# A change to a kernel

A Trainium2 kernel in raw Bass. Each change is traced through the code before it is run; then its result is given, and at the end why.

## The inputs

From the reference program:

~~~python
D_MODEL = 1024
BATCH = 1
SEQ = 256
DEPTH = 1
BLOCK = 128
A_GROUPS = 4
A_GROUP_DIM = 128
A_WIDTH = A_GROUPS * A_GROUP_DIM
B_HEADS = 4
B_QK_DIM = 64
B_V_DIM = 2 * B_QK_DIM
B_QK_WIDTH = B_HEADS * 2 * B_QK_DIM
B_WIDTH = B_HEADS * B_V_DIM
C_HEADS = 8
C_HEAD_DIM = 64
C_WIDTH = C_HEADS * C_HEAD_DIM
N_BRANCHES = 3
GATE_WIDTH = N_BRANCHES * D_MODEL
IN_SPLITS = (A_WIDTH, A_WIDTH, B_QK_WIDTH, B_QK_WIDTH, B_WIDTH, C_WIDTH, C_WIDTH, C_WIDTH, GATE_WIDTH)
IN_WIDTH = 2 * A_WIDTH + 2 * B_QK_WIDTH + B_WIDTH + 3 * C_WIDTH + GATE_WIDTH
N_EXPERTS = 16
N_GROUPS = 4
EXPERTS_PER_GROUP = N_EXPERTS // N_GROUPS
TOP_K = 2
D_FF_EXPERT = 512
EPS = 1e-6
kernel_name = "hybrid_gated_gmlp_diffattn_stickbreak_groupmoe"
_drawn_inputs = setup_inputs
def setup_inputs(seed: int = 0) -> dict:
    key = jax.random.key(seed)
    ks = jax.random.split(key, 20)
    f32 = jnp.float32
    resid = (2 * DEPTH) ** -0.5
    nrm = lambda k, shape, s: jax.random.normal(k, shape, dtype=f32) * s
    return {
        "x": nrm(ks[0], (BATCH, SEQ, D_MODEL), 1.0),
        "norm_mix_gain": 1.0 + nrm(ks[1], (DEPTH, D_MODEL), 0.02),
        "w_in": nrm(ks[2], (DEPTH, D_MODEL, IN_WIDTH), D_MODEL ** -0.5),
        "gmlp_w_s": nrm(ks[3], (DEPTH, A_GROUPS, BLOCK, BLOCK), BLOCK ** -0.5),
        "gmlp_b_s": 1.0 + nrm(ks[4], (DEPTH, A_GROUPS, BLOCK), 0.02),
        "gmlp_v_gain": 1.0 + nrm(ks[5], (DEPTH, A_WIDTH), 0.02),
        "diff_lambda": nrm(ks[6], (DEPTH, 4, B_QK_DIM), 0.1),
        "diff_subln_gain": 1.0 + nrm(ks[7], (DEPTH, B_V_DIM), 0.02),
        "w_up_a": nrm(ks[8], (DEPTH, A_WIDTH, D_MODEL), A_WIDTH ** -0.5),
        "w_up_b": nrm(ks[9], (DEPTH, B_WIDTH, D_MODEL), B_WIDTH ** -0.5),
        "w_up_c": nrm(ks[10], (DEPTH, C_WIDTH, D_MODEL), C_WIDTH ** -0.5),
        "w_out": nrm(ks[11], (DEPTH, D_MODEL, D_MODEL), D_MODEL ** -0.5 * resid),
        "norm_ffn_gain": 1.0 + nrm(ks[12], (DEPTH, D_MODEL), 0.02),
        "router_w": nrm(ks[13], (D_MODEL, N_EXPERTS), D_MODEL ** -0.5),
        "router_bias": nrm(ks[14], (N_EXPERTS,), 0.01),
        "moe_w1": nrm(ks[15], (DEPTH, N_EXPERTS, D_MODEL, D_FF_EXPERT), D_MODEL ** -0.5),
        "moe_w3": nrm(ks[16], (DEPTH, N_EXPERTS, D_MODEL, D_FF_EXPERT), D_MODEL ** -0.5),
        "moe_w2": nrm(ks[17], (DEPTH, N_EXPERTS, D_FF_EXPERT, D_MODEL), D_FF_EXPERT ** -0.5 * resid),
        "final_gain": 1.0 + nrm(ks[18], (D_MODEL,), 0.02),
    }
def setup_inputs(seed=0):
    import zlib
    import numpy as np
    out = dict(_drawn_inputs(seed))
    spreads = {}
    factors = {'norm_mix_gain': 2.781,
     'gmlp_b_s': 19.294,
     'gmlp_v_gain': 27.903,
     'final_gain': 24.51,
     'diff_lambda': 5.671,
     'diff_subln_gain': 64.0,
     'norm_ffn_gain': 8.0,
     'router_bias': 4.012}
    for name, (base, spread) in spreads.items():
        noise = np.random.default_rng([zlib.crc32(name.encode()), seed]).standard_normal(out[name].shape)
        drawn = base * np.exp(spread * noise) if base else spread * noise
        out[name] = __import__('jax').numpy.asarray(drawn.astype(out[name].dtype))
    for name, factor in factors.items():
        out[name] = (out[name] * factor).astype(out[name].dtype)
    return out
~~~

## The kernel

This version passes the check below. Parts that the changes do not touch are left out, as marked.

~~~python
from contextlib import ExitStack
import concourse.bass as bass
import concourse.mybir as mybir
F32 = mybir.dt.float32
F32R = mybir.dt.float32r
I32 = mybir.dt.int32
ALU = mybir.AluOpType
ACT = mybir.ActivationFunctionType
AX = mybir.AxisListType
P = 128
EPS = 1e-6
LAMBDA_INIT = 0.8 - 0.6
MASKED = -1e30
def trunk(nc, x, norm_mix_gain, w_in, gmlp_w_s, gmlp_b_s, gmlp_v_gain, diff_lambda, diff_subln_gain,
          w_up_a, w_up_b, w_up_c, w_out, norm_ffn_gain, router_w, router_bias,
          moe_w1, moe_w3, moe_w2, final_gain, out):
    T, D = x.shape[1], x.shape[2]
    TT, KD = T // P, D // P
# ... lines 19 to 40 left out
    CW = 512
# ... lines 42 to 53 left out
    HALF = CW // 2
# ... lines 55 to 58 left out
    assert D // CW == 2 and F == CW and E == 16 and T == ROWS and NGR * EG == E
# ... lines 60 to 98 left out
    with ExitStack() as ctx:
        def sb(name, shape, dt=F32):
            return ctx.enter_context(nc.sbuf_tensor(name, shape, dt))
        def sem(name):
            return ctx.enter_context(nc.semaphore(name))
        base = (nc.sbuf_base + 31) // 32 * 32
        ring_slab = sb("ring_slab", [P, RING * 4096 + 8192 + 4 * D + 2 * AW])
        SLOT = 4096 * 4
# ... lines 107 to 112 left out
        x_hi = at("x_hi", [P, KD, T], shared + 2 * SLOT)
        x_lo = at("x_lo", [P, KD, T], shared + 2 * SLOT + SLOT // 2)
# ... lines 115 to 117 left out
        WORK = RING * SLOT
# ... lines 119 to 122 left out
        merged_hi = at("merged_hi", [P, KD, T], WORK)
        merged_lo = at("merged_lo", [P, KD, T], WORK + 4 * 2048)
        H, X2, V = WORK + 4 * 8192, WORK + 4 * (8192 + TT * D), WORK + 4 * (8192 + 2 * TT * D)
        h_sb = at("h_sb", [P, TT, D], H, F32)
        xn = at("xn", [P, TT, D], X2, F32)
        v_gain = at("v_gain", [P, AW], V, F32)
        wsT = at("wsT", [P, NG, P], V + 4 * AW, F32)
        h_hi = at("h_hi", [P, TT, D], WORK + 4 * 4096)
        h_lo = at("h_lo", [P, TT, D], WORK + 4 * 6144)
        ye_hi = at("ye_hi", [P, 2, CW], H)
        ye_lo = at("ye_lo", [P, 2, CW], H + 4 * D)
        sel = at("sel", [P, TT, ROWS], V)
        selT = at("selT", [P, 2, T], V + 4 * AW)
        work = at("work", [P, 8192], WORK, F32)
        qbT = work[:, 0:1024].rearrange("p (h t) -> p h t", t=T)
        kbT = work[:, 1024:2048].rearrange("p (h t) -> p h t", t=T)
        vb = work[:, 2048:3072].rearrange("p (a n) -> p a n", a=TT)
        qcT = work[:, 3072:4096].rearrange("p (h t) -> p h t", t=T)
        kcT = work[:, 4096:5120].rearrange("p (h t) -> p h t", t=T)
        vc = work[:, 5120:6144].rearrange("p (a n) -> p a n", a=TT)
        va = work[:, 6144:7168].rearrange("p (a n) -> p a n", a=TT)
        uT = work[:, 7168:8192].rearrange("p (g t) -> p g t", t=T)
        hT = xn[:, :, :].rearrange("p a n -> p (a n)").rearrange("p (k t) -> p k t", t=T)
        xgT = work[:, 0:2048].rearrange("p (k j) -> p k j", j=ROWS)
        silu = work[:, 2048:2048 + F]
        he = work[:, 2560:2560 + F]
        heT = work[:, 3072:3584].rearrange("p (f j) -> p f j", j=P)
        same = work[:, 3584:4096]
        rs_diag = work[:, 2048:2304].rearrange("p (a t) -> p a t", t=P)
        w_diag = same.rearrange("p (c t) -> p c t", t=P)
        late = xn[:, :, :].rearrange("p a n -> p (a n)")
        slot_rows = late[:, 0:2 * T]
# ... lines 155 to 161 stand in the diff
        b_row = sb("b_row", [1, NG * P])
        rw = sb("rw", [P, KD, E])
        ffn_gain = sb("ffn_gain", [P, KD])
        block_gain = sb("block_gain", [P, KD])
        rbias = sb("rbias", [P, E])
        ident = sb("ident", [P, P])
        ones = sb("ones", [P, P])
        from_here = sb("from_here", [P, P])
        before = sb("before", [P, P])
# ... lines 171 to 178 left out
        gate = sb("gate", [P, TT, CW])
# ... lines 180 to 192 left out
        bank = ctx.enter_context(nc.psum_tensor("bank", [P, 8, 512], F32))
        PJ, UP, SC, TR, OV = 0, 2, 4, 6, 7
# ... lines 195 to 197 left out
        ld_x = [sem(f"ld_x{a}") for a in range(TT)]
        ld_gain, ld_small, ld_ws, ld_final, first_half = (
            sem(n) for n in ("ld_gain", "ld_small", "ld_ws", "ld_final", "first_half"))
        consts_pool, consts_dve = sem("consts_pool"), sem("consts_dve")
        ident_ready, rw_scaled = sem("ident_ready"), sem("rw_scaled")
        pool_step = sem("pool_step")
# ... lines 204 to 210 stand in the diff
        w_hi_first, w_hi_ready, w_lo_ready = sem("w_hi_first"), sem("w_hi_ready"), sem("w_lo_ready")
        y_hi_done = {name: sem("y_hi_done_" + name) for name in "BCA"}
        y_lo_done = {name: sem("y_lo_done_" + name) for name in "BCA"}
        proj_done = sem("proj_done")
        pj_taken = [sem("pj_taken0"), sem("pj_taken1")]
# ... lines 216 to 243 left out
        def full_at(i):
            return slot_full[i % MIX_RING], 16 * (i // MIX_RING + 1)
        def unit_at(q):
            return (first_half, 16) if q == 0 else full_at(unit_chunk(q)[0])
# ... lines 248 to 254 left out
        def hi_at(q):
            return (w_hi_first, 1) if q == 0 else (w_hi_ready, q)
        def part_of(tensor, q):
            c, how, h = unit_chunk(q)
            chunk = tensor[:, c % MIX_RING, :].rearrange("p (k n) -> p k n", k=4 if how == "up" else KD)
# ... lines 260 to 263 left out
        def raw(q):
            return part_of(ring, q)
        def lo(q):
            return part_of(ring_lo, q)
        def hi(q):
            return w_hi[q % HI_RING][:, :].rearrange("p (k n) -> p k n", k=raw(q).shape[1])
        SS, MS, RS, NRS = 0, 8, 16, 20
        LAMP, LAME, NLAM = 24, 26, 28
        NMAX, SUM, COEF = 32, 40, 48
# ... lines 273 to 278 stand in the diff
            return (PJ, UP) if s % 2 == 0 else (SC, TR)
        def out_bank(n):
            return UP if n == 0 else SC
        def turn_bank(a):
            return TR if a == 0 else PJ
# ... lines 284 to 288 left out
        def bank_view(c, half):
            b = bank[:, PJ + half, :]
# ... lines 291 to 296 left out
        def block_order(tensor, n, a):
            q = CW // KD
            return tensor[:, a, :].rearrange("p (k q) -> p q k", k=KD)[:, n * q:(n + 1) * q, :]
        def row_order(n, a):
            return h_sb[:, a, n * CW:(n + 1) * CW].rearrange("p (q k) -> p q k", k=KD)
        def z_banks(y):
            return (7, 6) if y else (6, 7)
        block = ctx.enter_context(nc.Block())
        @block.sync
# ... lines 306 to 312 stand in the diff
                    for e in range(2):
                        sp.dma_start(ring[:, slots[e], part],
                                     matrix[0, idx[e]].rearrange("(p k) n -> p (k n)", p=P)[:, part])\
                          .then_inc(landed[b], 16)
            for i in range(NC):
                if i >= MIX_RING:
                    sp.wait_ge(*unit_read(last_unit[i - MIX_RING]))
                dst = ring[:, i % MIX_RING, :].rearrange("p (k n) -> p k n", k=chunks[i].shape[1])
                if i == 0:
                    sp.dma_start(dst[:, :, 0:HALF], chunks[i][:, :, 0:HALF]).then_inc(first_half, 16)
                    sp.dma_start(dst[:, :, HALF:CW], chunks[i][:, :, HALF:CW]).then_inc(slot_full[0], 16)
                else:
                    sp.dma_start(dst, chunks[i]).then_inc(slot_full[i % MIX_RING], 16)
            def mixer_left(j):
# ... lines 327 to 332 left out
                sp.wait_ge(*unit_read(last))
# ... lines 334 to 338 left out
            def experts(rows, m):
                return [sp.value_load(plan[0:1, row, bass.ds(m, 1)], min_val=0, max_val=E - 1) for row in rows]
            sp.wait_ge(planned, 1)
            last = sp.value_load(plan[0:1, ROUNDS_ROW, 1:2], min_val=MAIN - 1, max_val=ROUNDS - 2)
            with sp.Fori(0, last) as m:
                this_y, next_x, next_y = experts((YA, YB), m), experts((XA, XB), m + 1), experts((YA, YB), m + 1)
                sp.wait_ge(w1_done, 2 * m + 1)
                load(W1_SLOTS[0], moe_w1, next_x, w1_in[0])
                sp.wait_ge(w3_done, 2 * m + 1)
                load(W3_SLOTS, moe_w3, this_y, w3_in)
                sp.wait_ge(y_done, 4 * m + 2)
                load(W2_SLOTS, moe_w2, this_y, w2_in)
                sp.wait_ge(w1_done, 2 * m + 2)
                load(W1_SLOTS[1], moe_w1, next_y, w1_in[1])
                sp.wait_ge(w3_done, 2 * m + 2)
                load(W3_SLOTS, moe_w3, next_x, w3_in)
                sp.wait_ge(y_done, 4 * m + 4)
                load(W2_SLOTS, moe_w2, next_x, w2_in)
            this_y = experts((YA, YB), last)
            sp.wait_ge(w3_done, 2 * last + 1)
            load(W3_SLOTS, moe_w3, this_y, w3_in)
            sp.wait_ge(y_done, 4 * last + 2)
            load(W2_SLOTS, moe_w2, this_y, w2_in)
            for a in range(TT):
                sp.wait_ge(rows_ready, a + 1)
                sp.dma_start(out[0, a * P:(a + 1) * P, :], xn[:, a, :]).then_inc(stored, 16)
            sp.wait_ge(stored, 16 * TT)
        @block.gpsimd
        def _(pool):
            pool.memset(ident[:, :], 0.0).then_inc(pool_step, 1)
            pool.wait_ge(pool_step, 1)
            pool.affine_select(out=ident[:, :], in_=ident[:, :], compare_op=ALU.not_equal, fill=1.0, base=0,
                               pattern=[[-1, P]], channel_multiplier=1).then_inc(ident_ready, 1)
            pool.memset(ones[:, :], 1.0).then_inc(pool_step, 1)
# ... lines 373 to 377 left out
            pool.affine_select(out=from_here[:, :], in_=ones[:, :], compare_op=ALU.is_ge, fill=0.0, base=0,
                               pattern=[[-1, P]], channel_multiplier=1).then_inc(consts_pool, 1)
            pool.affine_select(out=before[:, :], in_=ones[:, :], compare_op=ALU.is_gt, fill=0.0, base=0,
# ... lines 381 to 386 left out
            pool.affine_select(out=b_bias[:, :, 0:P], in_=b_bias[:, :, 0:P], compare_op=ALU.is_ge, fill=MASKED,
                               base=0, pattern=[[0, BH], [-1, P]], channel_multiplier=1)\
                .then_inc(bias_masked, 1)
            pool.affine_select(out=b_bias[:, :, P:W3], in_=b_bias[:, :, P:W3], compare_op=ALU.is_ge, fill=MASKED,
                               base=P, pattern=[[0, BH], [-1, 2 * P]], channel_multiplier=1)\
# ... lines 392 to 398 stand in the diff
                     (b_row[:, :], gmlp_b_s[0:1].rearrange("a g t -> a (g t)")),
                     (rw[:, :, :], router_w.rearrange("(k p) e -> p k e", p=P)),
                     (rbias[:, :], rows(router_bias))]
            for dst, src in small:
                pool.dma_start(dst, src).then_inc(ld_small, 16)
# ... lines 404 to 411 left out
            pool.tensor_tensor(rw[:, :, :], rw[:, :, :], ffn_gain[:, :].unsqueeze(2).to_broadcast([P, KD, E]),
                               ALU.mult).then_inc(rw_scaled, 1)
        @block.scalar
        def _(act):
            def square_sum(src, dst, width):
                act.activation(scratch_of(width), src, ACT.Square, accum_out=dst).then_inc(act_stat, 1)
            def scratch_of(width):
                return scratch[:, 0:width]
            def sqrt(dst, src, need):
# ... lines 421 to 437 stand in the diff
                act.wait_ge(*unit_at(q))
                if q >= HI_RING:
                    act.wait_ge(*unit_read(q - HI_RING))
# ... lines 441 to 446 stand in the diff
                    return
                act.wait_ge(proj_done, 2 * c + 1)
                act.activation(proj_dst(c, 0), bank_view(c, 0), ACT.Copy).then_inc(pj_taken[0], 1)
            def b_scores(h):
                q = h % 2
                act.wait_ge(b_max, h + 1)
                for m in range(2):
                    for blk, (lo, hi) in enumerate(((0, P), (P, W3))):
                        act.activation(prob[:, 2 * q + m, lo:hi], prob[:, 2 * q + m, lo:hi], ACT.Exp,
                                       bias=col(NMAX + 4 * q + 2 * blk + m),
                                       accum_out=col(SUM + 4 * q + 2 * blk + m)).then_inc(b_exp, 1)
                if h == 0:
                    act.wait_ge(dve_stat, 4)
                    act.activation(col(LAME, 2), col(LAMP, 2), ACT.Exp).then_inc(act_stat, 1)
            def b_turn(h):
# ... lines 462 to 464 left out
                act.activation(diffT[:, h % 2, :], bank[:, TR, 0:W3], ACT.Copy).then_inc(b_turn_taken, 1)
# ... lines 466 to 472 left out
            def b_norm(_):
                act.preload_act_table_set("sqrt_and_others")
                sqrt(col(RSB, TT * BH), col(MSB, TT * BH), 6)
                act.preload_act_table_set("natural_log_exp_and_others")
            def b_done(_):
                act.wait_ge(consts_dve, 5)
                for i, b in enumerate((TR, PJ)):
                    act.wait_ge(b_nturned, i + 1)
                    act.activation(y_hi["B"][:, 2 * i:2 * i + 2, :], bank[:, b, :].rearrange("p (h t) -> p h t", t=T),
                                   ACT.Copy, scale=sub_gain_scaled).then_inc(y_hi_done["B"], 1)
            def c_keep(h):
# ... lines 484 to 489 left out
                act.activation(w, w, ACT.Exp, scale=-1.0).then_inc(c_abs, 1)
# ... lines 491 to 495 left out
            def c_values(h):
                if h % 2:
# ... lines 498 to 501 left out
                    act.activation(y_hi["C"][:, t, :], bank[:, OV, (t % 2) * T:(t % 2 + 1) * T],
                                   ACT.Copy).then_inc(y_hi_done["C"], 1)
            def a_gelu_(_):
# ... lines 505 to 511 left out
                for a in range(TT):
                    if a:
                        act.wait_ge(act_stat, 6)
                    act.activation(mix_scratch, va[:, a, :], ACT.Square,
                                   accum_out=col(SSV + a)).then_inc(act_stat, 1)
                act.preload_act_table_set("sqrt_and_others")
            def a_norm(_):
                sqrt(col(RSV, TT), col(MSV, TT), 8)
                act.preload_act_table_set("sigmoid_and_others")
# ... lines 521 to 530 left out
            def ups(s):
                split_hi(set_unit(s, 2) + 3)
                if s == 1:
                    act.wait_ge(a_ready, TT)
                    act.activation(y_hi["A"][:, :, :], uT[:, :, :], ACT.Copy).then_inc(y_hi_done["A"], 1)
            def high_rows(n, a):
                act.wait_ge(h_ready, TT * n + a + 1)
                act.activation(block_order(h_hi, n, a), row_order(n, a), ACT.Copy).then_inc(h_hi_done, 1)
# ... lines 539 to 543 left out
            def merged_turn(h):
                for a in range(TT):
                    act.wait_ge(merged_turned, 2 * h + a + 1)
                    act.activation(merged_hi[:, 4 * h:4 * h + 4, a * P:(a + 1) * P],
                                   bank[:, PJ + a, :].rearrange("p (k t) -> p k t", t=P), ACT.Copy)\
# ... lines 549 to 556 left out
            def turned_rows(a):
                act.wait_ge(turned2, 2 * a + 1)
                act.activation(hT[:, 0:4, a * P:(a + 1) * P], bank[:, turn_bank(a), :].rearrange("p (k t) -> p k t", t=P),
                               ACT.Copy).then_inc(turn2_a, 1)
            act.preload_act_table_set("sqrt_and_others")
            for a in range(TT):
                act.wait_ge(h_ready, 3 + a)
                act.wait_ge(act_stat, 8 + a)
                act.activation(junk, h_sb[:, a, :], ACT.Square, accum_out=col(SS + a)).then_inc(act_stat, 1)
# ... lines 566 to 568 left out
            sqrt(col(RS, TT), col(MS, TT), 10)
            act.preload_act_table_set("natural_log_exp_and_others")
# ... lines 571 to 573 left out
            for a in range(TT):
                act.activation(rt[:, 0, a * E:(a + 1) * E], bank[:, SC, a * E:(a + 1) * E], ACT.Exp,
                               scale=col(NRS + a)).then_inc(aff_exp, 1)
            act.wait_ge(rs_rows_done, 1)
            act.activation(col_rows[:, 1, :].rearrange("p (c t) -> p c t", c=2),
                           bank[:, 6, 0:T].unsqueeze(1).to_broadcast([P, 2, T]), ACT.Copy).then_inc(rs_rows_ready, 1)
            act.preload_act_table_set("silu_and_others")
            def gathered_rows(b, k, count):
                act.wait_ge(filled, count)
                for i in range(2):
                    ins = act.activation(xgT[:, k + i, :], bank[:, b, i * ROWS:(i + 1) * ROWS], ACT.Copy,
                                         scale=block_gain[:, k + i:k + i + 1])
                ins.then_inc(xg_a, 1)
            def high_y(count, b, z):
                act.wait_ge(y_done, count)
                act.activation(ye_hi[:, b, :], bank[:, z, :], ACT.Copy).then_inc(ye_a, 1)
            def expert_pass(m, y, first=False):
# ... lines 591 to 594 left out
                else:
                    act.wait_ge(cols_done, 1)
                    act.activation(col(COLS, 4), bank[:, 4, 0:4], ACT.Copy).then_inc(cols_ready, 2)
                act.wait_ge(w1_done, n + 1)
                act.wait_ge(cols_ready, n + 1)
                act.activation(silu, bank[:, z1, :], ACT.Silu, scale=col(COLS + 2 * y + 1)).then_inc(silu_ready, 1)
# ... lines 601 to 603 left out
                elif first:
                    act.wait_ge(slot_rows_done, 1)
                    act.activation(slot_rows, bank[:, 4, :], ACT.Copy).then_inc(slot_rows_ready, 1)
                act.wait_ge(he_turned, n + 1)
                act.activation(heT[:, :, :], bank[:, z1, :].rearrange("p (f j) -> p f j", j=P),
                               ACT.Copy).then_inc(heT_ready, 1)
# ... lines 610 to 622 left out
            act.preload_act_table_set("sqrt_and_others")
            act.wait_ge(finished, 1)
            act.wait_ge(act_stat, 11)
            for a in range(TT):
                if a:
                    act.wait_ge(act_stat, 11 + a)
                act.activation(gate[:, :, :], bank[:, a:4:2, :], ACT.Square,
                               accum_out=col(SS + a)).then_inc(act_stat, 1)
            for a in range(TT):
                sqrt(col(RS + a), col(MS + a), 12 + 2 * a)
        @block.vector
        def _(dve):
# ... lines 635 to 639 left out
            def mean_inverse(dst, src, width):
                stat(dve.tensor_scalar(dst, src, 1.0 / width, EPS, ALU.mult, ALU.add))
                stat(dve.reciprocal(dst, dst))
            def split_lo(q):
                if q >= NU:
                    return
                dve.wait_ge(*hi_at(q))
                dve.tensor_tensor(lo(q), raw(q), hi(q).bitcast(F32), ALU.subtract).then_inc(w_lo_ready, 1)
            dve.wait_ge(pool_step, 6)
            dve.tensor_copy(dist, dist_i).then_inc(consts_dve, 1)
            dve.tensor_copy(iota[:, :], iota_i[:, :]).then_inc(consts_dve, 1)
# ... lines 651 to 656 stand in the diff
            dve.memset(cap_e[:, 0:FIRST], float(J))
            thirds = LEFT // 4
            for i, (rows, first) in enumerate(((3 * STRIP, ROWS + P), (J, ROWS), (J, ROWS + J),
                                               (STRIP, ROWS + P + 3 * STRIP))):
                part = slice(i * thirds, (i + 1) * thirds)
                dve.memset(cap_r[:, part], float(rows))
                dve.tensor_scalar(base_r[:, part], iota[:, 0:thirds], float(ROWS), float(first - 1), ALU.mult, ALU.add)
            dve.memset(plan_f[:, :, :], 0.0)
            dve.memset(sums[:, :, :], 0.0).then_inc(consts_dve, 1)
# ... lines 666 to 688 stand in the diff
            def proj(c, half):
                split_lo(2 * c + half + 2)
                by_rows = PROJ[c] in BY_ROWS
                for b in range(2):
                    if (half if by_rows else b == half) and (b or PROJ[c] in (UA, VA)):
                        dve.wait_ge(proj_done, 2 * c + b + 1)
                        dve.tensor_copy(proj_dst(c, b), bank_view(c, b)).then_inc(pj_taken[b], 1)
            def b_scores(h):
# ... lines 697 to 701 left out
                for m in range(2):
                    dve.scalar_tensor_tensor(out=prob[:, 2 * q + m, :], in0=bank[:, SC + m, 0:W3], scalar=B_SCALE,
                                             in1=b_bias[:, h, :], op0=ALU.mult, op1=ALU.add).then_inc(b_comb, 1)
                dve.wait_ge(b_comb, 7 * h + 2)
                for blk, (lo, hi) in enumerate(((0, P), (P, W3))):
                    dve.tensor_reduce(col(NMAX + 4 * q + 2 * blk, 2), p2[:, :, lo:hi], AX.X, ALU.max)\
# ... lines 708 to 711 left out
            def b_combine(h):
                q = h % 2
                if h == 0:
# ... lines 715 to 720 left out
                    dve.wait_ge(act_stat, 4)
                    dve.scalar_tensor_tensor(out=col(NLAM), in0=col(LAME + 1), scalar=-LAMBDA_INIT, in1=col(LAME),
                                             op0=ALU.add, op1=ALU.subtract).then_inc(consts_dve, 1)
# ... lines 724 to 727 left out
                dve.reciprocal(col(COEF + 4 * q, 4), col(SUM + 4 * q, 4)).then_inc(b_comb, 1)
# ... lines 729 to 734 left out
                for blk, (lo, hi) in enumerate(((0, P), (P, W3))):
                    ins = dve.tensor_scalar(prob[:, 2 * q + 1, lo:hi], prob[:, 2 * q + 1, lo:hi],
# ... lines 737 to 739 left out
                for blk, (lo, hi) in enumerate(((0, P), (P, W3))):
                    ins = dve.scalar_tensor_tensor(out=diff[:, q, lo:hi], in0=prob[:, 2 * q, lo:hi],
                                                   scalar=col(COEF + 4 * q + 2 * blk), in1=prob[:, 2 * q + 1, lo:hi],
# ... lines 743 to 748 left out
            def b_norm(_):
                dve.wait_ge(b_ov_a, TT * BH)
                mean_inverse(col(MSB, TT * BH), col(SSB, TT * BH), P)
                dve.wait_ge(act_stat, 5)
                dve.wait_ge(b_ov_d, BH)
                o8 = o_b[:, :, :, :].rearrange("p a h n -> p (a h) n")
                dve.tensor_tensor(o8, o8, col(RSB, TT * BH).unsqueeze(2).to_broadcast([P, TT * BH, P]), ALU.mult)\
                   .then_inc(b_normed, 1)
            def b_done(_):
                for i, b in enumerate((TR, PJ)):
                    dve.wait_ge(y_hi_done["B"], i + 1)
                    dve.scalar_tensor_tensor(out=y_lo["B"][:, 2 * i:2 * i + 2, :],
                                             in0=bank[:, b, :].rearrange("p (h t) -> p h t", t=T),
                                             scalar=sub_gain_scaled, in1=y_hi["B"][:, 2 * i:2 * i + 2, :].bitcast(F32),
                                             op0=ALU.mult, op1=ALU.subtract).then_inc(y_lo_done["B"], 1)
            def c_scores(h):
# ... lines 765 to 769 left out
                dve.scalar_tensor_tensor(out=prob[:, h % 4, :], in0=bank[:, SC + h % 2, 0:W3], scalar=C_SCALE,
# ... lines 771 to 776 left out
            def c_logits(h):
                dve.wait_ge(c_summed, h + 1)
                dve.tensor_tensor(prob[:, h % 4, :], prob[:, h % 4, :], bank[:, UP + h % 2, 0:W3],
                                  ALU.subtract).then_inc(c_lo, 1)
            def c_values(h):
                if h % 2:
                    t = h // 2
                    dve.wait_ge(y_hi_done["C"], t + 1)
                    dve.tensor_tensor(y_lo["C"][:, t, :], bank[:, OV, (t % 2) * T:(t % 2 + 1) * T],
                                      y_hi["C"][:, t, :].bitcast(F32), ALU.subtract).then_inc(y_lo_done["C"], 1)
            def a_norm(_):
                dve.wait_ge(act_stat, 7)
                mean_inverse(col(MSV, TT), col(SSV, TT), AW)
                dve.wait_ge(act_stat, 8)
# ... lines 791 to 802 left out
            def ups(s):
                split_lo(set_unit(s, 2) + 2)
                if s == 2:
                    dve.wait_ge(y_hi_done["A"], 1)
                    dve.tensor_tensor(y_lo["A"][:, :, :], uT[:, :, :], y_hi["A"][:, :, :].bitcast(F32),
                                      ALU.subtract).then_inc(y_lo_done["A"], 1)
# ... lines 809 to 822 left out
            def merged_turn(h):
                for a in range(TT):
                    dve.wait_ge(merged_hi_ready, 2 * h + a + 1)
                    dve.tensor_tensor(merged_lo[:, 4 * h:4 * h + 4, a * P:(a + 1) * P],
                                      bank[:, PJ + a, :].rearrange("p (k t) -> p k t", t=P),
                                      merged_hi[:, 4 * h:4 * h + 4, a * P:(a + 1) * P].bitcast(F32),
                                      ALU.subtract).then_inc(merged_lo_ready, 1)
            def low_rows(n, a):
                dve.wait_ge(h_hi_done, TT * n + a + 1)
                dve.tensor_tensor(block_order(h_lo, n, a), row_order(n, a),
                                  block_order(h_hi, n, a).bitcast(F32), ALU.subtract).then_inc(h_lo_done, 1)
# ... lines 834 to 858 left out
            dve.wait_ge(act_stat, 10)
            mean_inverse(col(MS, TT), col(SS, TT), D)
            turned_rows(1)
            dve.wait_ge(act_stat, 11)
            dve.tensor_scalar(col(NRS, TT), col(RS, TT), -1.0, None, ALU.mult).then_inc(nrs_ready, 1)
            dve.tensor_tensor(rs_diag, ident[:, :].unsqueeze(1).to_broadcast([P, TT, P]),
                              col(RS, TT).unsqueeze(2).to_broadcast([P, TT, P]), ALU.mult).then_inc(rs_diag_ready, 1)
# ... lines 866 to 934 left out
            dve.tensor_copy(counts, bank[:, SC + 1, 0:E]).then_inc(counts_taken, 1)
# ... lines 936 to 1000 left out
            tt(r(8), r(6), r(7), ALU.subtract)
            step(dve.scalar_tensor_tensor(out=r(9), in0=r(4), scalar=1.0, in1=r(8), op0=ALU.min, op1=ALU.mult))
            tt(r(10), r(7), r(9), ALU.add)
            def of_choice(dst, value):
                tt(rt[:, 11:13, :], first_two, value.unsqueeze(1).to_broadcast([P, 2, TT * E]), ALU.mult)
                step(dve.tensor_reduce(dst.rearrange("p (c a) -> p c a", c=2),
                                       rt[:, 11:13, :].rearrange("p c (a e) -> p c a e", e=E), AX.X, ALU.add))
            def spread(diag, columns, ready):
                dve.tensor_tensor(diag, ident[:, :].unsqueeze(1).to_broadcast([P, 4, P]),
                                  columns.unsqueeze(2).to_broadcast([P, 4, P]), ALU.mult).then_inc(ready, 1)
# ... lines 1011 to 1014 left out
            tt(gates2, gates2, col(RS, TT).unsqueeze(1).to_broadcast([P, 2, TT]), ALU.mult)
# ... lines 1016 to 1028 left out
            def pass_rows(steps, y, columns):
# ... lines 1030 to 1038 left out
                dve.tensor_tensor(weighed, same.unsqueeze(1).to_broadcast([P, 2, 2 * T]), col_rows,
# ... lines 1040 to 1042 left out
            def gathered_rows(k, count):
                dve.wait_ge(filled, count)
                dve.tensor_tensor(xgT[:, k:k + 2, :], bank[:, 4, :].rearrange("p (k j) -> p k j", j=ROWS),
                                  block_gain[:, k:k + 2].unsqueeze(2).to_broadcast([P, 2, ROWS]),
                                  ALU.mult).then_inc(xg_d, 1)
            def low_y(count, b, z):
                dve.wait_ge(ye_a, count)
                dve.tensor_tensor(ye_lo[:, b, :], bank[:, z, :], ye_hi[:, b, :].bitcast(F32),
                                  ALU.subtract).then_inc(ye_d, 1)
# ... lines 1052 to 1092 left out
            for a in range(TT):
                dve.wait_ge(act_stat, 12 + a)
                mean_inverse(col(MS + a), col(SS + a), D)
            dve.wait_ge(ld_final, 16)
            for a in range(TT):
                dve.wait_ge(act_stat, 14 + a)
                dve.scalar_tensor_tensor(out=xn[:, a, :].rearrange("p (b n) -> p b n", b=2), in0=bank[:, a:4:2, :],
                                         scalar=col(RS + a), in1=gain[:, :].rearrange("p (b n) -> p b n", b=2),
                                         op0=ALU.mult, op1=ALU.mult).then_inc(rows_ready, 1)
# ... lines 1102 to 1135 stand in the diff
                return ins
            def standing_rows(b, q, s_hi, s_lo, k0, first, last, done=None):
                for a in range(TT):
                    rows = slice(a * P, (a + 1) * P)
                    for part, (w, sp) in enumerate(((hi(q), s_hi), (hi(q), s_lo), (lo(q), s_hi))):
                        if part == 2 and a == 0:
                            pe.wait_ge(w_lo_ready, q + 1)
                        for k in range(4):
                            ins = pe.matmul(bank[:, b + a, :], sp[:, k0 + k, rows], w[:, k, :],
                                            start=(first and part + k == 0), stop=(last and part == 2 and k == 3))
                    if done is not None:
                        ins.then_inc(done, 1)
            def proj(c, half):
                q = 2 * c + half
                pe.wait_ge(*hi_at(q))
                if PROJ[c] in BY_ROWS:
# ... lines 1152 to 1154 left out
                    standing_rows(PJ, q, x_hi, x_lo, 4 * half, half == 0, half == 1, proj_done if half else None)
# ... lines 1156 to 1160 left out
                standing_w(bank[:, PJ + half, :], q).then_inc(proj_done, 1)
            def b_scores(h):
# ... lines 1163 to 1167 left out
                for block in range(TT):
                    for m in range(2):
                        rows = slice(m * BQ, (m + 1) * BQ)
                        if block == 0:
                            pe.matmul(bank[:, SC + m, 0:P], qbT[rows, h, 0:P], kbT[rows, h, 0:P], start=True, stop=True)
                        else:
                            ins = pe.matmul(bank[:, SC + m, P:W3], qbT[rows, h, P:T], kbT[rows, h, :],
                                            start=True, stop=True)
                ins.then_inc(b_scored, 1)
            def b_turn(h):
# ... lines 1178 to 1182 left out
                for i in range(3):
                    ins = pe.transpose(bank[:, TR, i * P:(i + 1) * P], diff[:, h % 2, i * P:(i + 1) * P], ident[:, :])
# ... lines 1185 to 1197 left out
            def b_done(_):
# ... lines 1199 to 1201 left out
                for b, first in ((TR, 0), (PJ, 2)):
                    for i in range(4):
                        h, a = first + i // 2, i % 2
                        ins = pe.transpose(bank[:, b, i * P:(i + 1) * P], o_b[:, a, h, :], ident[:, :])
                    ins.then_inc(b_nturned, 1)
            def c_scores(h):
# ... lines 1208 to 1216 left out
                for block in range(TT):
                    for m in range(2):
                        rows = slice(m * CD, (m + 1) * CD)
                        if block == 0:
                            pe.matmul(bank[:, SC + m, 0:T], kcT[rows, t, 0:P], qcT[rows, t, :], start=True, stop=True)
                        else:
                            pe.matmul(bank[:, SC + m, T:W3], kcT[rows, t, P:T], qcT[rows, t, P:T],
                                      start=True, stop=True).then_inc(c_scored, 1)
            def c_sums(h):
# ... lines 1226 to 1230 left out
                w, b = diff[:, h % 2, :], bank[:, UP + h % 2, :]
                pe.matmul(b[:, 0:W3], from_here[:, :], w, start=True, stop=False, skip_group_check=True)
                pe.matmul(b[:, P:T], ones[:, :], w[:, T:W3], start=False, stop=True, skip_group_check=True)\
# ... lines 1234 to 1453 left out
            pe.matmul(bank[:, 4, 0:P], ident[:, :], ident[:, :], start=True, stop=True).then_inc(finished, 1)
# ... lines 1455 to 1471 left out
~~~

## The check

Each version is built for the chip and then run in the instruction-level simulator with its race detector on. The run must end, and the outputs must be finite and agree with the reference within bounds. A version can fail by a data race, a semaphore race, a deadlock, NaN or inf, wrong values, a read of memory that it has not written, or a refusal by the build. The simulator fills memory that was never written with NaN and refuses most reads of bytes that still belong to an earlier tile. The race detector takes semaphore waits and drains, with what follows from them, as order. Queue order serves between TensorE's matmuls and transposes, except in the row-tile case below; on another engine it does not order a compute instruction's write after an earlier compute instruction's read, whatever the distance. It also counts as data races, when nothing orders them, two engines on one PSUM bank and 32-partition quadrant, reads included; two matmuls from different row tiles of one tiling mode into one bank and quadrant; and two Pool instructions in which different Q7 cores both read or both write the same 16 partitions, the cores being counted from each operand's start partition. A wait on an engine's compute instruction covers its earlier compute instructions. Most reads of SBUF or PSUM bytes last written under another tensor's name are refused, padding included.

## Change 1, to the kernel above

~~~diff
--- before.py
+++ after.py
@@ -155,7 +155,8 @@
         col_rows = late[:, 2 * T:6 * T].rearrange("p (i t) -> p i t", i=2)
         scratch = work[:, 4096:5120]
         gated_up = scratch.rearrange("p (a n) -> p a n", a=TT)
-        gain_row = work[0:1, 0:D]
+        gain_rows = work[0:KD, 0:P]
+        rs_diags = xn[:, :, 0:P]
         gain = sb("gain", [P, D])
         sub_gain = sb("sub_gain", [P, 1])
         lam_in = sb("lam_in", [P, 4, BQ])
@@ -204,7 +205,8 @@
         ws_masked = sem("ws_masked")
         bias_scaled, bias_masked = sem("bias_scaled"), sem("bias_masked")
         act_stat, dve_stat = sem("act_stat"), sem("dve_stat")
-        gain_spread, xn_ready = sem("gain_spread"), sem("xn_ready")
+        head_mean, head_rs, head_diag = sem("head_mean"), sem("head_rs"), sem("head_diag")
+        gain_turned, gain_ready = sem("gain_turned"), sem("gain_ready")
         turned = sem("turned")
         turn_taken_a, turn_taken_d = sem("turn_taken_a"), sem("turn_taken_d")
         ws_turned, wsT_ready = sem("ws_turned"), sem("wsT_ready")
@@ -273,6 +275,7 @@
         SSB, MSB, RSB = 56, 64, 72
         SSV, MSV, RSV = 80, 82, 84
         COLS, SLOTS, SLOT0, GATES = 100, 104, 108, 110
+        MIX_GAIN = 116
         def col(c, n=1):
             return st[:, c:c + n]
         def set_banks(s):
@@ -306,7 +309,7 @@
         def _(sp):
             for a in range(TT):
                 sp.dma_start(h_sb[:, a, :], x[0, a * P:(a + 1) * P, :]).then_inc(ld_x[a], 16)
-            sp.dma_start(gain_row, norm_mix_gain).then_inc(ld_gain, 16)
+            sp.dma_start(gain_rows, norm_mix_gain.rearrange("a (k p) -> (a k) p", p=P)).then_inc(ld_gain, 16)
             def load(slots, matrix, idx, landed):
                 for b in range(2):
                     part = slice(b * 2048, (b + 1) * 2048)
@@ -392,7 +395,7 @@
                 .then_inc(bias_masked, 1)
             def rows(ap):
                 return ap.partition_broadcast(P)
-            pool.wait_ge(first_half, 16)
+            pool.wait_ge(*full_at(1))
             pool.dma_start(ws, gmlp_w_s[0].rearrange("g t s -> t g s")).then_inc(ld_ws, 16)
             small = [(lam_in[:, :, :], rows(diff_lambda[0])), (v_gain[:, :], rows(gmlp_v_gain[0])),
                      (sub_gain[:, :], diff_subln_gain[0].rearrange("(p a) -> p a", a=1)),
@@ -421,17 +424,19 @@
                 act.wait_ge(dve_stat, need)
                 act.activation(dst, src, ACT.Sqrt).then_inc(act_stat, 1)
             act.preload_act_table_set("sqrt_and_others")
-            for a in range(TT):
-                act.wait_ge(ld_x[a], 16)
-                if a:
-                    act.wait_ge(act_stat, a)
-                square_sum(h_sb[:, a, :], col(SS + a), D)
-            sqrt(col(RS, TT), col(MS, TT), 2)
-            for g in range(4):
-                act.wait_ge(turned, g + 1)
-                act.activation(x_hi[:, 2 * g:2 * g + 2, :], bank[:, SC + g, :].rearrange("p (k t) -> p k t", t=T),
-                               ACT.Copy).then_inc(turn_taken_a, 1)
-            act.preload_act_table_set("natural_log_exp_and_others")
+            act.wait_ge(ld_x[0], 16)
+            square_sum(h_sb[:, 0, :], col(SS), D)
+            act.wait_ge(head_mean, 2)
+            act.activation(col(RS), col(MS), ACT.Sqrt).then_inc(head_rs, 1)
+            act.wait_ge(ld_x[1], 16)
+            act.wait_ge(act_stat, 1)
+            square_sum(h_sb[:, 1, :], col(SS + 1), D)
+            sqrt(col(RS + 1), col(MS + 1), 2)
+            act.wait_ge(gain_ready, 1)
+            for k in range(KD):
+                act.wait_ge(turned, k + 1)
+                act.activation(x_hi[:, k, :], bank[:, SC + k // 2, k % 2 * T:(k % 2 + 1) * T], ACT.Copy,
+                               scale=col(MIX_GAIN + k)).then_inc(turn_taken_a, 1)
             def split_hi(q):
                 if q >= NU:
                     return
@@ -441,6 +446,7 @@
                 act.activation(hi(q), raw(q), ACT.Copy).then_inc(w_hi_ready, 1)
             for q in (1, 2):
                 split_hi(q)
+            act.preload_act_table_set("natural_log_exp_and_others")
             def proj(c, half):
                 split_hi(2 * c + half + 3)
                 if half != (PROJ[c] in BY_ROWS) or PROJ[c] in (UA, VA):
@@ -651,6 +657,28 @@
             dve.wait_ge(consts_dve, 2)
             for h in range(BH):
                 dve.tensor_scalar(b_bias[:, h, :], dist, -SLOPES[h], None, ALU.mult).then_inc(bias_scaled, 1)
+            dve.wait_ge(act_stat, 1)
+            dve.tensor_scalar(col(MS), col(SS), 1.0 / D, EPS, ALU.mult, ALU.add).then_inc(head_mean, 1)
+            dve.wait_ge(head_mean, 1)
+            dve.reciprocal(col(MS), col(MS)).then_inc(head_mean, 1)
+            dve.wait_ge(ident_ready, 1)
+            dve.wait_ge(head_rs, 1)
+            dve.tensor_scalar(rs_diags[:, 0, :], ident[:, :], col(RS), None, ALU.mult).then_inc(head_diag, 1)
+            dve.wait_ge(gain_turned, 1)
+            dve.tensor_copy(col(MIX_GAIN, KD), bank[:, UP, 0:KD]).then_inc(gain_ready, 1)
+            dve.wait_ge(act_stat, 2)
+            mean_inverse(col(MS + 1), col(SS + 1), D)
+            dve.wait_ge(act_stat, 3)
+            dve.tensor_scalar(rs_diags[:, 1, :], ident[:, :], col(RS + 1), None, ALU.mult).then_inc(head_diag, 1)
+            dve.wait_ge(*unit_at(0))
+            dve.tensor_copy(hi(0), raw(0)).then_inc(w_hi_first, 1)
+            for k in range(KD):
+                dve.wait_ge(turn_taken_a, k + 1)
+                dve.scalar_tensor_tensor(out=x_lo[:, k, :], in0=bank[:, SC + k // 2, k % 2 * T:(k % 2 + 1) * T],
+                                         scalar=col(MIX_GAIN + k), in1=x_hi[:, k, :].bitcast(F32),
+                                         op0=ALU.mult, op1=ALU.subtract).then_inc(turn_taken_d, 1)
+            split_lo(0)
+            split_lo(1)
             dve.tensor_copy(col(SLOT0), dist[:, 0:1])
             dve.tensor_scalar(desc, iota[:, 0:E], -1.0, float(E), ALU.mult, ALU.add)
             dve.tensor_scalar(base_e[:, 0:FIRST], iota[:, 0:FIRST], float(J), -1.0, ALU.mult, ALU.add)
@@ -666,23 +694,6 @@
             dve.wait_ge(consts_dve, 3)
             for row, expert in ((XB, 1), (YA, 2), (YB, 3)):
                 dve.memset(plan_f[:, row, 0:1], float(expert))
-            dve.wait_ge(act_stat, 2)
-            mean_inverse(col(MS, TT), col(SS, TT), D)
-            dve.wait_ge(act_stat, 3)
-            dve.wait_ge(gain_spread, 2)
-            for a in range(TT):
-                dve.scalar_tensor_tensor(out=xn[:, a, :].rearrange("p (b n) -> p b n", b=2),
-                                         in0=h_sb[:, a, :].rearrange("p (b n) -> p b n", b=2), scalar=col(RS + a),
-                                         in1=bank[:, PJ:PJ + 2, :], op0=ALU.mult, op1=ALU.mult).then_inc(xn_ready, 1)
-            dve.wait_ge(*unit_at(0))
-            dve.tensor_copy(hi(0), raw(0)).then_inc(w_hi_first, 1)
-            for g in range(4):
-                dve.wait_ge(turn_taken_a, g + 1)
-                dve.tensor_tensor(x_lo[:, 2 * g:2 * g + 2, :],
-                                  bank[:, SC + g, :].rearrange("p (k t) -> p k t", t=T),
-                                  x_hi[:, 2 * g:2 * g + 2, :].bitcast(F32), ALU.subtract).then_inc(turn_taken_d, 1)
-            split_lo(0)
-            split_lo(1)
             def ws_turn(_):
                 dve.wait_ge(ws_turned, 1)
                 dve.tensor_copy(wsT[:, :, :], bank[:, TR, :].rearrange("p (g t) -> p g t", t=P)).then_inc(wsT_ready, 1)
@@ -1102,34 +1113,34 @@
         @block.tensor
         def _(pe):
             pe.wait_ge(pool_step, 2)
+            pe.wait_ge(ident_ready, 1)
+            for i in range(5):
+                pe.matmul(bank[:, UP + 1, 0:T], ident[:, :], ones[:, :].unsqueeze(1).to_broadcast([P, 2, P]),
+                          start=True, stop=True)
             pe.wait_ge(ld_gain, 16)
-            for b in range(2):
-                pe.matmul(bank[:, PJ + b, :], ones[0:1, :], gain_row[:, b * CW:(b + 1) * CW], start=True, stop=True)\
-                  .then_inc(gain_spread, 1)
-            pe.wait_ge(ident_ready, 1)
+            pe.transpose(bank[:, UP, 0:KD], gain_rows, ident[0:KD, 0:KD]).then_inc(gain_turned, 1)
             for a in range(TT):
-                pe.wait_ge(xn_ready, a + 1)
+                pe.wait_ge(head_diag, a + 1)
                 for k in range(KD):
-                    ins = pe.transpose(bank[:, SC + k // 2, (k % 2) * T + a * P:(k % 2) * T + (a + 1) * P],
-                                       xn[:, a, k * P:(k + 1) * P], ident[:, :])
-                    if a and k % 2:
+                    ins = pe.matmul(bank[:, SC + k // 2, (k % 2) * T + a * P:(k % 2) * T + (a + 1) * P],
+                                    h_sb[:, a, k * P:(k + 1) * P], rs_diags[:, a, :], start=True, stop=True)
+                    if a:
                         ins.then_inc(turned, 1)
-            pe.wait_ge(turn_taken_a, 4)
             def ws_turn(_):
                 pe.wait_ge(ws_masked, 1)
-                pe.wait_ge(turn_taken_d, 4)
+                pe.wait_ge(turn_taken_d, KD)
                 for g in range(NG):
                     ins = pe.transpose(bank[:, TR, g * P:(g + 1) * P], ws[:, g, :], ident[:, :])
                 ins.then_inc(ws_turned, 1)
             def standing_w(dst, q):
                 parts = ((hi(q), x_hi), (hi(q), x_lo), (lo(q), x_hi))
                 for part, (w, xp) in enumerate(parts):
-                    if q == 0 and part == 1:
-                        pe.wait_ge(turn_taken_d, 4)
                     if part == 2:
                         pe.wait_ge(w_lo_ready, q + 1)
                     for i in range(2):
                         for k in range(KD):
+                            if q == 0 and i == 0 and part < 2:
+                                pe.wait_ge((turn_taken_a, turn_taken_d)[part], k + 1)
                             ins = pe.matmul(dst[:, i * T:(i + 1) * T], w[:, k, i * P:(i + 1) * P], xp[:, k, :],
                                             start=(part + i + k == 0), stop=(part == 2 and k == KD - 1),
                                             skip_group_check=True)
~~~

### Trace

1. The hunks in order.
- Aliases: `gain_row` (`work[0:1, 0:D]`) becomes `gain_rows = work[0:KD, 0:P]`; `rs_diags = xn[:, :, 0:P]` is new.
- Semaphores: `gain_spread`, `xn_ready` go; `head_mean`, `head_rs`, `head_diag`, `gain_turned`, `gain_ready` arrive.
- Columns: `MIX_GAIN = 116`, eight columns of `st`.
- Sync: the gain is loaded as 8 rows of 128.
- Pool: `first_half` wait becomes `full_at(1)`.
- Scalar: head statistics split per row tile; `x_hi` taken in 8 pieces with a gain scale; the table preload moves below `split_hi`.
- Vector: head chain, gain copy, diagonals, `x_lo` in 8 pieces, `split_lo(0)`/`split_lo(1)` move up; the old block goes.
- Tensor: 5 matmuls to bank UP+1, the gain transpose to bank UP, 16 matmuls to banks SC..SC+3, `turned` now counted per k; the `turn_taken_a` wait is removed and waits move into `standing_w`.

2. Gain load and layout. `norm_mix_gain.rearrange("a (k p) -> (a k) p", p=P)` gives [8, 128], matching `work[0:8, 0:128]`. The transpose gives `bank[p, UP, k] = gain[128k + p]`. `x_hi[:, k, :]` holds feature 128k + p on partition p, since the stationary operand is `h_sb[:, a, k*P:(k+1)*P]`. The gain index agrees with the feature index. PE waits `ld_gain` 16 and `ident_ready` 1 first, so both operands of the transpose are written.

3. Is the product right? A matmul computes lhsT.T @ rhs: `h_sb` block transposed times diag(rs) gives x[t, d]·rs[t] at [d, t]. Gain is applied per partition by ACT's `scale=col(MIX_GAIN + k)` and by DVE's `scalar=`. The values are as intended, and low part = gain·bank − hi is consistent.

4. Statistics chain. ACT: square 0 makes `act_stat` 1. DVE: waits `act_stat` 1, writes MS (`head_mean` 1), waits 1, reciprocal (`head_mean` 2). ACT waits 2, square root, `head_rs` 1. DVE writes `rs_diags[:, 0]`, `head_diag` 1. ACT square 1 gives `act_stat` 2, after a wait for 1 that protects the shared scratch. DVE `mean_inverse` on column MS+1 takes `dve_stat` to 2, and `sqrt(..., 2)` gives `act_stat` 3. DVE waits 3 and writes the second diagonal, `head_diag` 2. The total `act_stat` of 3 and `dve_stat` of 2 equal the old totals (two squares and one square root; one `mean_inverse`), so the later thresholds 4, 5, 6 keep their meaning. No cycle appears: between those two, DVE needs `gain_turned`, which PE issues before its first `head_diag` wait.

5. Does PE read `h_sb` after its load? `head_diag` 1 follows `head_rs` 1, which follows ACT's wait on `ld_x[0]`; `head_diag` 2 follows `act_stat` 3, which follows `ld_x[1]`. Both row tiles are covered transitively.

6. Who writes `MIX_GAIN` before its readers? DVE copies it from bank UP and increments `gain_ready`; ACT waits `gain_ready` 1 before the k loop. DVE's own read as a scalar operand comes after `turn_taken_a` 1, which comes after ACT's wait on `gain_ready`, so a same-engine stale read is excluded. The width of `st` is on a line left out.

7. The warm-up matmuls write bank 3 (UP+1), 256 columns, from `ident` and `ones`. `pool_step` 2 covers `ones`. No one else uses bank 3 at this point, and DVE reads only bank 2, so those two are in separate banks.

8. The removal of the `xn_ready` and `gain_spread` producers: the printed old waits on them are removed too. Pool's `full_at(1)` is `slot_full[1]`, 16, raised by the second chunk's DMA, which waits on nothing for `i < MIX_RING`; `MIX_RING` itself is left out.

9. Now the transposed banks. PE, a = 0: k = 0..7 writes columns (k % 2)·256 + 0..127 of banks 4,4,5,5,6,6,7,7. For a = 1 PE writes columns (k % 2)·256 + 128..255 of the same banks, with `if a: ins.then_inc(turned, 1)`.
- k = 0: bank 4, columns 128:256, `turned` = 1.
- k = 1: bank 4, columns 384:512, `turned` = 2.
- k = 2: bank 5, `turned` = 3.
- k = 7: bank 7, `turned` = 8.
ACT for k = 0 runs `act.wait_ge(turned, k + 1)`, that is 1, then reads `bank[:, SC + 0, 0:256]`, bank 4. Does anything hold PE's k = 1, a = 1 write to bank 4 until that read is done, or hold the read until that write is done? PE has no wait between k = 0 and k = 1. ACT's other wait is `gain_ready`, raised by DVE after `gain_turned`, which is earlier than all of these matmuls. Neither orders the pair.

10. The columns differ (0:256 against 384:512), so could the overlap be harmless? The Trainium skill's PSUM page says a collision goes by bank and 32-partition quadrant, not by address, and that disjoint columns of one bank still collide. Both accesses cover all 128 partitions. The old line `if a and k % 2` raised `turned` only once both halves of a bank were complete, and ACT then read the whole bank. That pairing is what the per-k count drops. The same clash recurs at k = 2/3, 4/5, 6/7.

11. ACT against DVE in the same banks. After ACT's k = 0, `turn_taken_a` = 1. DVE waits `turn_taken_a, k + 1` = 1 and reads `bank[:, SC, 0:256]`, bank 4. ACT goes on to k = 1, waits only `turned` 2, and reads `bank[:, SC, 256:512]`, also bank 4. ACT has no wait on `turn_taken_d`; DVE needs only 1 and not 2. Two engines read one bank and the same quadrants with no order. The same PSUM page includes read against read among collisions. At k = 6/7 it happens again in bank 7. For odd k, DVE reads bank 4 while ACT is in bank 5, which is clean.

12. Remaining places. `standing_w` for q = 0, i = 0 waits `turn_taken_a` k + 1 in part 0 and `turn_taken_d` k + 1 in part 1; after k = 7 both are 8, so i = 1 and part 2 are covered. Its destination is bank PJ, untouched by the head now. `ws_turn` waits `turn_taken_d` 8 (KD) before bank 6, which covers both ACT and DVE reads. `hi(0)` is written by DVE before its `turn_taken_a` loop, so `hi_at(0)` is met without needing PE. No deadlock is seen. Start flags on a = 1 clear bits in the bank but not data, so the a = 0 columns survive.

13. Weighing. The arithmetic, counts and waits close. Two families of unordered accesses remain: PE writing the odd k of a bank while ACT reads the even k, and ACT reading the odd k while DVE reads the even k. Neither depends on the schedule, since the detector takes waits and drains, with what follows from them, as order between two engines, and none of these orders either pair here. The first to be met is PE against ACT in bank 4. The forecast is a data race through a PSUM bank conflict.

Verdict before the run: it fails with a data race (chance of passing: 4 in 100).

### Result

The version failed with a data race.

~~~text
PsumBankConflict: PSUM bank conflict (core 0): Activation READ(bank) and the earlier PE WRITE(bank) both use PSUM bank 4, partitions 0-31, and nothing orders them: the earlier instruction is PE instruction #16 and engine Activation is only synchronized with PE instructions through #15.
Prior Instruction I-1716 :  PE Matmult out=[dt.float32@bank_set+2432:[[4096, 128], [1, 128]]] in=[dt.float32@xn_69_set+1024:[[2048, 128], [1, 128]], dt.float32@h_sb_68_set+1152:[[2048, 128], [1, 128]]] start_tensor_calc=True stop_tensor_calc=True tile_size=(128, 128) tile_position=(0, 0)  update:S[turned]++1
Current Instruction I-459 : ACT Activation wait:S[turned]>=1 out=[dt.float32r@x_hi_55_set:[[2048, 128], [1, 256]]] in=[dt.float32@bank_set+2048:[[4096, 128], [1, 256]], 0, dt.float32@st_set+116:[[128, 128], [1, 1]], 0] func=ActivationFunctionType.Copy  update:S[turn_taken_a]++1
~~~

## Trying a fix

Step 9 found it: PE #16 is its k = 1, a = 1 write at bank_set+2432, and Activation waits `turned` 1, covering #15. Step 11's Activation–Vector clash is mended too. A repair can make both readers wait for the whole bank's count; the eight pieces stay.

~~~diff
--- before.py
+++ after.py
@@ -435,5 +435,5 @@
             act.wait_ge(gain_ready, 1)
             for k in range(KD):
-                act.wait_ge(turned, k + 1)
+                act.wait_ge(turned, k // 2 * 2 + 2)
                 act.activation(x_hi[:, k, :], bank[:, SC + k // 2, k % 2 * T:(k % 2 + 1) * T], ACT.Copy,
                                scale=col(MIX_GAIN + k)).then_inc(turn_taken_a, 1)
@@ -674,5 +674,5 @@
             dve.tensor_copy(hi(0), raw(0)).then_inc(w_hi_first, 1)
             for k in range(KD):
-                dve.wait_ge(turn_taken_a, k + 1)
+                dve.wait_ge(turn_taken_a, k // 2 * 2 + 2)
                 dve.scalar_tensor_tensor(out=x_lo[:, k, :], in0=bank[:, SC + k // 2, k % 2 * T:(k % 2 + 1) * T],
                                          scalar=col(MIX_GAIN + k), in1=x_hi[:, k, :].bitcast(F32),
~~~

Activation now enters a bank after both of its a = 1 writes, and Vector after both Activation reads, so each bank passes from PE to Activation to Vector. The highest counts waited for are 8, which both producers reach, and neither producer waits on its reader here, so no cycle arises. The remaining risk is a second fault on left-out lines, such as an alias of `ws` or a use of `xn` and `work` early on. Chance of passing: 87 in 100.

The patched version passed the check.

The run confirms that the two waits together close the fault; neither hunk was run alone, and the patched version was not run on a chip. The patch cures the fault: the four thresholds it changes in each of the two loops, at k = 0, 2, 4 and 6, hold each reader back until the stage before it has left the bank. It gives up the overlap inside a bank, which was the conflict itself. The eight pieces and the gain scale stay. The feared fault on left-out lines did not appear.

## Why change 1 failed

The deciding rule is the one that step 10 takes from the Trainium skill's PSUM page, and the check states it too: two engines on one bank and 32-partition quadrant conflict, whatever the columns, reads included. Before the change, `if a and k % 2` counted finished banks, ACT read a whole bank in one instruction, and DVE followed on that instruction's count. By the page's measurements, a chip whose streams overlap here can raise `PSUM_COLLISION` and read wrong data (not run).

The trace in hindsight. The forecast was right, and steps 9 and 10 decided it. One count is short: step 13 says that two families remain, but there is a third. DVE's read of an even k waits only for `turn_taken_a` k + 1, which follows only `turned` k + 1, so it is also unordered against PE's a = 1 write of the odd k in the same bank. The patched version orders that pair too, since ACT's read now follows both writes. Step 12 is also wrong that `hi_at(0)` is met without needing PE: DVE waits for `gain_turned` 1, which PE raises, before it writes `hi(0)`. This makes no deadlock, since PE issues that transpose before its first `head_diag` wait.

Step 11's clash, ACT's read of an odd k against DVE's read of the even k before it, was not reported, since the run stopped at the first fault. It follows from the same rule, and the patched version does not have it: DVE there waits for `turn_taken_a` 2, 2, 4, 4, 6, 6, 8, 8.

Step 6 left the width of `st` open; the message shows rows of 128 columns, so 116 to 123 fit. Step 8 rested on `MIX_RING`, which is left out; the patched version keeps that wait and ends.

To carry over. When a change splits a whole-bank PSUM read or its semaphore count into per-slice pieces, check that any two engines' accesses to that bank and a common 32-partition quadrant are still ordered, also where they touch different slices: the PE writer against each reader, and the first reader against the second.
